# A change to a kernel

A Trainium2 kernel in raw Bass for eight cores. Each change is traced through the code before it is run; then its result is given, and at the end why.

## The inputs

From the reference program:

~~~python
D_MODEL = 1024
BATCH = 16
SEQ = 2048
DEPTH = 1
HEAD_DIM = 64
HEADS_PER_GROUP = 8
DILATED_GROUPS = ((128, 1), (512, 4), (2048, 16))
N_ATTN_HEADS = HEADS_PER_GROUP * len(DILATED_GROUPS)
ATTN_QKV_WIDTH = N_ATTN_HEADS * HEAD_DIM
ATTN_OUT_WIDTH = HEADS_PER_GROUP * HEAD_DIM
N_FOURIER_GROUPS = 4
FOURIER_GROUP_DIM = 128
FOURIER_WIDTH = N_FOURIER_GROUPS * FOURIER_GROUP_DIM
D_FF = 4 * D_MODEL
NUM_BUCKETS = 32
REL_MAX_DISTANCE = 1024
Q_OFF = 0
K_OFF = Q_OFF + ATTN_QKV_WIDTH
V_OFF = K_OFF + ATTN_QKV_WIDTH
F_OFF = V_OFF + ATTN_QKV_WIDTH
GA_OFF = F_OFF + FOURIER_WIDTH
GF_OFF = GA_OFF + D_MODEL
IN_WIDTH = GF_OFF + D_MODEL
DEEPNORM_ALPHA = (2 * DEPTH) ** 0.25
DEEPNORM_BETA = (8 * DEPTH) ** -0.25
LN_EPS = 1e-5
NEG_INF = -1e30
def setup_inputs(seed: int = 0) -> dict:
    key = jax.random.key(seed)
    ks = jax.random.split(key, 16)
    f32 = jnp.float32
    nrm = lambda k, shape, scale: jax.random.normal(k, shape, f32) * scale
    return {
        "x": nrm(ks[0], (BATCH, SEQ, D_MODEL), 1.0),
        "rel_bias": nrm(ks[1], (NUM_BUCKETS, N_ATTN_HEADS), 0.1),
        "w_in": nrm(ks[2], (DEPTH, D_MODEL, IN_WIDTH), D_MODEL ** -0.5),
        "w_fourier_out": nrm(ks[3], (DEPTH, FOURIER_WIDTH, D_MODEL), DEEPNORM_BETA * FOURIER_WIDTH ** -0.5),
        "w_attn_out": nrm(ks[4], (DEPTH, ATTN_OUT_WIDTH, D_MODEL), DEEPNORM_BETA * ATTN_OUT_WIDTH ** -0.5),
        "w_out": nrm(ks[5], (DEPTH, D_MODEL, D_MODEL), DEEPNORM_BETA * D_MODEL ** -0.5),
        "ln1_g": 1.0 + nrm(ks[6], (DEPTH, D_MODEL), 0.02),
        "ln1_b": nrm(ks[7], (DEPTH, D_MODEL), 0.02),
        "w_up": nrm(ks[8], (DEPTH, D_MODEL, D_FF), D_MODEL ** -0.5),
        "b_up": nrm(ks[9], (DEPTH, D_FF), 0.02),
        "w_down": nrm(ks[10], (DEPTH, D_FF, D_MODEL), DEEPNORM_BETA * D_FF ** -0.5),
        "b_down": nrm(ks[11], (DEPTH, D_MODEL), 0.02),
        "ln2_g": 1.0 + nrm(ks[12], (DEPTH, D_MODEL), 0.02),
        "ln2_b": nrm(ks[13], (DEPTH, D_MODEL), 0.02),
    }
~~~

## The kernel

This version passes the check below. Parts that the changes do not touch are left out, as marked.

~~~python
import numpy as np
import ml_dtypes
import concourse.bass as bass
import concourse.mybir as mybir
from concourse.bass_utils import run_bass_kernel_spmd
F32 = mybir.dt.float32
BF16 = mybir.dt.bfloat16
AF = mybir.ActivationFunctionType
ALU = mybir.AluOpType
NCORES = 8
S = 2048
D = 1024
NSEQ = 2
DFF = 4096
ALPHA = 2.0 ** 0.25
EPS = 1e-5
NEG = -30000.0
GROUPS = ((128, 1), (512, 4), (2048, 16))
POOL_BYTES = 207 * 1024 + 768
TOT = 200704
class Res:
    __slots__ = ("name", "writers", "readers", "inherit", "excl")
    def __init__(self, name, inherit=(), excl=False):
        self.name = name
        self.excl = excl
        self.writers = []
        self.readers = []
        self.inherit = list(inherit)
class Op:
    __slots__ = ("eng", "fn", "deps", "dma", "sem", "val", "signal", "idx")
class KB:
    ENGS = ("pe", "act", "dve", "pool", "sp")
    def __init__(self, nc):
        self.nc = nc
        self.ops = {e: [] for e in self.ENGS}
        self.n = 0
        self.ndma = 0
        self.NDMASEM = 16
        self.nsw = 0
        self.dma_last = [None] * self.NDMASEM
        self.dma_cnt = [0] * self.NDMASEM
        self.out_dmas = []
    def op(self, eng, fn, reads=(), writes=(), dma=False, is_out=False, after=()):
        o = Op()
        o.eng, o.fn, o.dma, o.signal, o.idx = eng, fn, dma, False, self.n
        self.n += 1
        deps = list(after)
        for r in reads:
            deps += r.inherit
            deps += r.writers
            if r.excl:
                deps += [q for q in r.readers if q.eng != eng]
        for r in writes:
            deps += r.inherit
            deps += r.writers
            deps += r.readers
        if dma and eng == "pool":
            o.sem, o.val = ("sw", self.nsw), 16
            self.nsw += 1
            o.signal = True
        elif dma:
            j = self.ndma % self.NDMASEM
            self.ndma += 1
            if self.dma_last[j] is not None:
                deps.append(self.dma_last[j])
            self.dma_cnt[j] += 1
            o.sem, o.val = j, 16 * self.dma_cnt[j]
            self.dma_last[j] = o
            o.signal = True
        else:
            o.sem, o.val = None, None
        seen = set()
        o.deps = []
        for d in deps:
            if d.idx in seen or d is o:
                continue
            seen.add(d.idx)
            if d.eng == "pe" and eng == "pe" and not d.dma:
                continue
            o.deps.append(d)
            d.signal = True
        for r in reads:
            r.readers.append(o)
        for r in writes:
            r.writers = [o]
            r.readers = []
            r.inherit = []
        self.ops[eng].append(o)
        if is_out:
            self.out_dmas.append(o)
        return o
    def emit(self):
        nc = self.nc
        esem = {e: nc.alloc_semaphore("s_" + e) for e in self.ENGS}
        dsem = {j: nc.alloc_semaphore("d_%d" % j) for j in range(self.NDMASEM)}
        for j in range(self.nsw):
            dsem[("sw", j)] = nc.alloc_semaphore("w_%d" % j)
# ... lines 98 to 128 left out
            def _(eng):
                run("sp", eng)
            @block.scalar
            def _(eng):
                run("act", eng)
            @block.vector
            def _(eng):
                run("dve", eng)
            @block.gpsimd
            def _(eng):
                run("pool", eng)
            @block.tensor
            def _(eng):
                run("pe", eng)
class Mem:
    def __init__(self, nc):
        self.pool = nc.alloc_sbuf_tensor("pool", [128, POOL_BYTES // 4], F32)
        self.regions = []
    def at(self, name, start, nbytes, nres=1):
# ... lines 148 to 166 left out
        return rs
    def free(self, *names):
        for nm in names:
            hit = [reg for reg in self.regions if reg[4] == nm and reg[3]]
            assert len(hit) == 1, nm
            hit[0][3] = False
    def view(self, off, dtype, shape, parts=128, p0=0):
        n = 1
        for s_ in shape:
# ... lines 176 to 188 left out
def t5_buckets(rel):
    half = 16
    ret = np.where(rel > 0, half, 0)
    n = np.abs(rel)
    max_exact = half // 2
    n_f = np.maximum(n, 1).astype(np.float32)
    large = max_exact + (np.log(n_f / max_exact) / np.log(1024 / max_exact) * (half - max_exact)).astype(np.int32)
    large = np.minimum(large, half - 1)
    return (ret + np.where(n < max_exact, n, large)).astype(np.int32)
def build(debug=None, nseq=NSEQ):
    nc = bass.Bass("TRN2", target_bir_lowering=False)
    kb = KB(nc)
    mem = Mem(nc)
    def din(name, shape, dt=F32):
        return nc.dram_tensor(name, list(shape), dt, kind="ExternalInput").ap()
# ... lines 204 to 222 left out
    out_d = nc.dram_tensor("out", [NSEQ, S, D], F32, kind="ExternalOutput").ap()
    dbg_d = None
    if debug is not None:
        dbg_d = nc.dram_tensor("dbg", list(debug[1]), debug[2], kind="ExternalOutput").ap()
    banks = [nc.alloc_psum_tensor("bank%d" % i, [128, 512], F32) for i in range(8)]
    bres = [Res("bank%d" % i, excl=True) for i in range(8)]
    bank_free = list(range(8))
    def next_bank():
        i = bank_free.pop(0)
        return banks[i], bres[i]
    def bfree(br):
        i = bres.index(br)
        assert i not in bank_free
        bank_free.append(i)
    cur = [0]
    def const(name, dtype, shape, nres=1):
        n = 1
        for s_ in shape:
            n *= s_
        nb = (n * (4 if dtype == F32 else 2) + 31) // 32 * 32
        off = cur[0]
        cur[0] += nb
        return mem.view(off, dtype, shape), mem.at(name, off, nb, nres)
    identb, identb_r = const("identb", BF16, [128])
    ccsc, ccsc_r = const("ccsc", BF16, [128])
    alt, alt_r = const("alt", BF16, [2])
# ... lines 249 to 252 left out
    BASE = cur[0]
    assert BASE + TOT <= POOL_BYTES, BASE
    def place(s, name, dtype, shape, off, parts=128, nres=1):
        n = 1
        for s_ in shape:
            n *= s_
        nb = n * (4 if dtype == F32 else 2)
        assert off + nb <= TOT, name
        a = BASE + (off if s % 2 == 0 else TOT - off - nb)
        return mem.view(a, dtype, shape, parts), mem.at(name, a, nb, nres)
    def dma(eng, out, in_, reads=(), writes=(), is_out=False, after=()):
        return kb.op(eng, lambda e: e.dma_start(out=out, in_=in_), reads, writes, dma=True, is_out=is_out, after=after)
    dma("sp", identb, identb_d, writes=identb_r)
# ... lines 266 to 269 left out
    BUP = 40
    evac_rr = [0]
    def evac_copy(out, in_, reads, writes, scale=None, eng=None):
        if eng is None:
            eng = ("act", "dve")[evac_rr[0] % 2]
            evac_rr[0] += 1
        if eng == "act":
            if scale is None:
                return kb.op("act", lambda e: e.activation(out=out, in_=in_, func=AF.Copy), reads, writes)
            return kb.op("act", lambda e: e.activation(out=out, in_=in_, func=AF.Copy, scale=scale), reads, writes)
        if scale is None:
            return kb.op("dve", lambda e: e.tensor_copy(out=out, in_=in_), reads, writes)
        return kb.op("dve", lambda e: e.tensor_scalar(out=out, in0=in_, scalar1=scale, scalar2=None, op0=ALU.mult),
                     reads, writes)
    def mm(out, lhsT, rhs, start, stop, reads, writes, skip=False):
        if skip:
            return kb.op("pe", lambda e: e.matmul(out, lhsT, rhs, start=start, stop=stop, skip_group_check=True),
                         reads, writes)
        return kb.op("pe", lambda e: e.matmul(out, lhsT, rhs, start=start, stop=stop), reads, writes)
    class Ring:
        def __init__(self, n, nbuf, load):
            self.n, self.nbuf, self.load, self.nxt = n, nbuf, load, 0
        def need(self, k):
            lim = min(self.n - 1, k + self.nbuf - 1)
            while self.nxt <= lim:
                self.load(self.nxt, self.nxt % self.nbuf)
                self.nxt += 1
    wout_s = nc.dram_tensor("wout_s", [128, 8 * D], BF16).ap()
    wup_s = nc.dram_tensor("wup_s", [8, 128, 8 * 512], BF16).ap()
    wdn_s = nc.dram_tensor("wdn_s", [8, 128, 32 * 128], BF16).ap()
# ... lines 300 to 304 left out
    cast_jobs += [(wdn_s[i], wdn_d[i].rearrange("p c n -> p (c n)"), [wdn_sr[i]]) for i in range(8)]
    def emit_scratch_casts(n):
        for _ in range(n):
            if cast_jobs:
                o_, i_, r_ = cast_jobs.pop(0)
                dma("pool", o_, i_, writes=r_)
    den_s = nc.dram_tensor("den_s", [1, 2 * S], F32).ap()
    rden_s = nc.dram_tensor("rden_s", [1, 2 * S], F32).ap()
# ... lines 313 to 316 left out
    def finish_debug(ap, rs):
        dma("sp", dbg_d, ap, reads=rs, is_out=True)
        raise _Stop()
# ... lines 320 to 329 left out
        def load_x(tq, h0, h1, res):
            dma("pool", q.xT[:, :, tq * 512 + h0:tq * 512 + h1], xt_d[s, tq][:, :, h0:h1], after=q.gate, writes=res)
        def load_tab(k, b):
            n = 256 if pairs[k][1] == 2 else 1024
            dma("pool", q.tab[:, b, 0:n], tab_d[k][:, 0:n], after=q.gate, writes=[q.tab_r[b]])
# ... lines 335 to 349 left out
    if True:
        def run_seq(s):
# ... lines 352 to 356 left out
            def xr_of(tq):
                return [xT_r[0], xT_r[4]] if tq == 0 else [xT_r[tq]]
            Vs = [place(s, "V%d" % g, BF16, [16, 8, 65], 82944 + 16640 * g) for g in range(3)]
            def ones_col(g):
                kb.op("dve", lambda e: e.memset(Vs[g][0][:, :, :, 64:65], 1.0), writes=Vs[g][1])
# ... lines 362 to 372 left out
                            def ev(bk=bk, br=br, dc=dc):
                                v = bk[:, :].rearrange("p (j n) -> p j n", j=4)
                                evac_copy(wfc[:, dc, 0:256].rearrange("p (j n) -> p j n", j=4),
                                          v[:, :, 0:64], [br], [wfc_r[dc]], eng="act")
                                evac_copy(wfc[:, dc, 256:260].unsqueeze(2), v[:, :, 64:65], [br], [wfc_r[dc]],
                                          eng="act")
                                evac_copy(wfc[:, dc, 260:516].rearrange("p (j n) -> p j n", j=4)[:, :, 1:64],
                                          v[:, :, 65:128], [br], [wfc_r[dc]], eng="act")
                                bfree(br)
# ... lines 382 to 384 left out
            def v_chunk(g, d, nkc, c):
                for _ in v_chunk_steps(g, d, nkc, c, None):
                    pass
# ... lines 388 to 405 left out
                        def ev(bk=bk, br=br):
                            evac_copy(Vs[g][0][:, c, :, 0:64], bk[:, :].rearrange("p (h e) -> p h e", h=8), [br],
                                      Vs[g][1], eng=eng)
                            bfree(br)
# ... lines 410 to 428 left out
                        def ev(dst=dst, src=src, bk=bk, br=br, which=which):
                            evac_copy(dst, src, [br], [qk_r[wb * 2 + which]],
                                      scale=(0.125 if which == 0 else None), eng=eng)
                            bfree(br)
# ... lines 433 to 437 left out
            def run_late():
                for fn in late:
                    fn()
                late.clear()
# ... lines 442 to 453 left out
            def tab_exp(k):
                n = 256 if pairs[k][1] == 2 else 1024
                kb.op("act", lambda e: e.activation(out=tab[:, k % 3, 0:n], in_=tab[:, k % 3, 0:n], func=AF.Exp),
                      [tab_r[k % 3]], [tab_r[k % 3]])
# ... lines 458 to 464 left out
            PT_r = PTa_r + PTb_r
            rbc, rbc_r = place(s, "rbc", F32, [2, S], 165632, parts=64)
            rd, rd_r = place(s, "rd", F32, [32], 182016)
            if s > 0:
# ... lines 469 to 471 left out
            accs = [(acc0, acc0_r), None]
            def norm_dma(pp_):
                acc, acc_r = accs[pp_ % 2]
                dma("sp", den_s, acc[64:65, :, :].rearrange("o e t -> o (e t)"), reads=acc_r, writes=den_sr)
                dma("sp", rd, den_s.rearrange("o (p j) -> (o p) j", j=32), reads=den_sr, writes=rd_r)
            def norm_rec():
                kb.op("dve", lambda e: e.reciprocal(out=rd, in_=rd), rd_r, rd_r)
                dma("sp", rden_s.rearrange("o (p j) -> (o p) j", j=32), rd, reads=rd_r, writes=rden_sr)
                return dma("sp", rbc.rearrange("p e t -> p (e t)"), rden_s.to_broadcast([64, 2 * S]), reads=rden_sr, writes=rbc_r)
            def norm_mul(pp_, part=None):
                acc, acc_r = accs[pp_ % 2]
                attnT, attnT_r = attn_t
                for tq in range(4) if part is None else (part,):
                    for e2 in range(2):
                        cs = slice(tq * 512, (tq + 1) * 512)
                        kb.op("dve", (lambda cs, e2: lambda e: e.tensor_tensor(
                            out=attnT[64 * e2:64 * e2 + 64, pp_, cs], in0=acc[0:64, e2, cs], in1=rbc[:, e2, cs],
                            op=ALU.mult))(cs, e2), [acc_r[e2]] + rbc_r, [attnT_r[pp_ if pp_ < 3 else 3 + tq]])
            pt_cnt = [0]
            pending_norm = None
            def proj_steps(k, eng=None):
                wqk_ring.need(k)
                for which in range(2):
                    for tq in range(4):
                        for _ in proj_block(k, which, tq, eng):
                            yield
            def v_steps(g, eng=None):
                d = GROUPS[g][1]
                wv_ring.need(g)
                ones_col(g)
                for c in range(16):
                    for _ in v_chunk_steps(g, d, S // d // 128, c, eng):
                        yield
            H = S // 2
            def fold(c):
                b = c % 2
                lo = 1 if c == 0 else 0
                x0 = xT[:, :, 128 * c + lo:128 * c + 128]
                x1 = xT[:, :, S - 128 * c - lo:S - 128 * c - 128:-1]
                for eo, op in ((0, ALU.add), (1, ALU.subtract)):
                    kb.op("dve", (lambda b, lo, x0, x1, eo, op: lambda e: e.tensor_tensor(
                        out=xeo[:, b, eo, :, lo:128], in0=x0, in1=x1, op=op))(b, lo, x0, x1, eo, op),
                        xT_r, [xeo_r[b]])
                if c == 0:
                    kb.op("dve", lambda e: e.tensor_copy(out=xeo[:, 0, 0, :, 0:1], in_=xT[:, :, 0:1]), xT_r, [xeo_r[0]])
                    kb.op("dve", lambda e: e.memset(xeo[:, 0, 1, :, 0:1], 0.0), (), [xeo_r[0]])
            def ab_steps():
                for c in range(8):
                    for eo, n0, n1 in ((0, 0, 260), (1, 260, 516)):
                        if len(bank_free) < 2:
                            run_late()
                        bk, br = next_bank()
                        for dc in range(8):
                            mm(bk[:, 0:n1 - n0], xeo[:, c % 2, eo, dc, :], wfc[:, dc, n0:n1], dc == 0, dc == 7,
                               [xeo_r[c % 2], wfc_r[dc]], [br])
                            if dc == 7:
                                def ev(bk=bk, br=br, c=c, eo=eo, n0=n0, n1=n1):
                                    evac_copy(AB[:, c, n0:n1], bk[:, 0:n1 - n0], [br], [AB_r[2 * c + eo]], eng="act")
                                    bfree(br)
                                    if eo == 1 and c + 2 < 8:
                                        fold(c + 2)
                                late.append(ev)
                            yield
                bk, br = next_bank()
                a1024, a1024_r = fx["a1024"]
                for dc in range(8):
                    mm(bk[0:1, 0:260], xT[:, dc, H:H + 1], wfc[:, dc, 0:260], dc == 0, dc == 7, xT_r + [wfc_r[dc]], [br])
                    if dc == 7:
                        def ev2(bk=bk, br=br):
                            evac_copy(a1024, bk[0:1, 0:260], [br], a1024_r, eng="act")
                            bfree(br)
                        late.append(ev2)
                    yield
            def dense_for(k):
                if k < 2:
                    for _ in v_steps(k + 1, "act"):
                        yield
                if k + 1 < len(pairs):
                    for _ in proj_steps(k + 1, "act"):
                        yield
                if k == 11:
                    for _ in ab_steps():
                        yield
                if s == 0 and k in (2, 3):
                    for _ in range(16):
                        next(wfc_gen, None)
                        yield
            wfc_gen = wfc_steps() if s == 0 else iter(())
            fx = {}
            NDENSE = [192, 192] + [80 if s == 0 else 64] * 2 + [64] * 7 + [144]
            AB, AB_r = place(s, "AB", BF16, [8, 516], 182144, nres=16)
            xeo, xeo_r = place(s, "xeo", BF16, [2, 2, 8, 128], 190400, nres=2)
            for pair_i, (pp, g) in enumerate(pairs):
                if True:
                    win, d = GROUPS[g]
                    L = S // d
                    nkc = L // 128
                    wb = pair_i % 2
                    def make_head(e2, g=g, d=d, L=L, nkc=nkc, pp=pp, wb=wb, ts=pair_i % 3, fresh=pair_i % 3 == 0):
                        hg = 2 * pp + e2
                        b0 = 64 * e2
# ... lines 573 to 587 left out
                        def emit_qk(bi):
                            run_late()
                            bk, br = next_bank()
                            sbanks[bi] = (bk, br)
                            first = True
                            for (c, q0, w, j0, bank_i, bcol) in visits:
                                if bank_i != bi:
                                    continue
                                mm(bk[:, bcol:bcol + w], kT[:, c * 128:(c + 1) * 128], qT[:, q0:q0 + w],
                                   first, False, qkres, [br], skip=True)
                                first = False
                                yield
                        def emit_exp(bi, pb):
                            bk, br = sbanks.pop(bi)
                            vs = [v for v in visits if v[4] == bi]
# ... lines 603 to 627 left out
                        cur = [0, 0, None]
                        def emit_pv(bi, pb, pend):
                            for pc in pieces:
                                if pc[0] == bi:
                                    queue.append(pc + (pb,))
                            while cur[0] < 4:
# ... lines 634 to 670 left out
                                cur[1], cur[2] = 0, None
                        return nb, emit_qk, emit_exp, emit_pv
                    heads = [make_head(0), make_head(1)]
                    items = [(hd, bi) for bi in range(heads[0][0]) for hd in heads]
                    def qk_pair(ii):
                        gens = [it[0][1](it[1]) for it in items[ii:ii + 2]]
                        while gens:
                            for gn in list(gens):
                                if next(gn, 0) == 0:
                                    gens.remove(gn)
                    qk_pair(0)
                    dense = dense_for(pair_i)
                    per = NDENSE[pair_i] // len(items)
                    if pair_i >= 1:
                        emit_scratch_casts(1)
                    tab_ring.need(pair_i)
                    if pair_i == 10:
                        mem.free("V2")
                        fx["dft0"] = place(s, "dft0", BF16, [2, 8, 512], 116224, nres=2)
                    if pair_i == 11:
                        mem.free("V1", "acc0", "wqk")
                        fx["dft1"] = place(s, "dft1", BF16, [2, 8, 512], 99584, nres=2)
                        c1024, c1024_r = place(s, "c1024", BF16, [S], 149248, parts=1)
                        a1024, a1024_r = place(s, "a1024", BF16, [260], 153344, parts=1)
                        fx["a1024"] = (a1024, a1024_r)
                        dma("sp", c1024, c1024_d, writes=c1024_r)
                        wao, wao_r = place(s, "wao", BF16, [4, D], 65536)
                        dma("pool", wao, wao_d, writes=wao_r)
                    if pair_i >= 10:
                        tb, tb_r = fx["dft%d" % (pair_i - 10)]
                        for k in range(2):
                            dma("sp", tb[:, k], dft_d[pair_i - 10, k], writes=[tb_r[k]])
                    pend = []
                    last = None
                    for ii, it in enumerate(items):
                        pb = pt_cnt[0] % 5
                        pt_cnt[0] += 1
                        it[0][2](it[1], pb)
                        for fn in late:
                            fn()
                        late.clear()
                        for mfn in pend:
                            mfn()
                        pend = []
                        if ii == 4 and pair_i + 1 < len(pairs):
                            tab_exp(pair_i + 1)
                        if pending_norm is not None and pair_i % 3 == 0 and ii == len(items) - 2:
                            norm_rec()
                        if pending_norm is not None and pair_i % 3 == 1 and ii >= len(items) - 4:
                            norm_mul(pending_norm, ii - len(items) + 4)
                            if ii == len(items) - 1:
                                pending_norm = None
                        if pair_i == 10 and ii in (8, 10):
                            fold((ii - 8) // 2)
                        if ii % 2 == 0 and ii + 2 < len(items):
                            qk_pair(ii + 2)
                        for _ in range(per):
                            next(dense, None)
                        if last is not None:
                            last[0][0][3](last[0][1], last[1], pend)
                        last = (it, pb)
                    for _ in dense:
                        pass
# ... lines 734 to 739 left out
                    if s == 0 and pair_i == 3:
# ... lines 741 to 743 left out
                        attn_t = place(s, "attnT", BF16, [4, S], 49152, nres=7)
                    if pair_i == 2:
                        mem.free("wv")
                        accs[1] = place(s, "acc1", F32, [2, S], 32768, parts=65, nres=2)
                if pair_i % 3 == 2:
                    norm_dma(pp)
                    pending_norm = pp
            mem.free("tab", "PT", "PT2", "V0", "qk")
            attnT, attnT_r = attn_t
            wfo, wfo_r = place(s, "wfo", BF16, [4, D], 73728)
            wgs = [place(s, "wgA", BF16, [2, 8, 128], 145152, nres=2)]
            def load_wg(k, b):
                dma("pool", wgs[b][0], wg_d.rearrange("(a c) p k n -> c p a k n", a=2)[k], writes=wgs[b][1])
            load_wg(0, 0)
            psb, psb_r = place(s, "psb", F32, [4, 512], 132864, nres=4)
            nyq, nyq_r = place(s, "nyq", BF16, [S], 141056, parts=4, nres=2)
            reft, reft_r = place(s, "reft", BF16, [4, S], 81920, nres=8)
            AEr = AB_r[0::2]
            AOr = AB_r[1::2]
            msl = ((0, 128), (128, 256), (256, 260))
            for kt in range(2):
                k0 = kt * 512
                pb = [next_bank() for _ in range(3)]
                dftb, dftb_r = fx["dft%d" % kt]
                for c in range(8):
                    for m in range(3):
                        a, z = msl[m]
                        mm(pb[m][0][0:z - a, :], AB[:, c, a:z], dftb[:, 0, c, :], c == 0, False,
                           [AEr[c], dftb_r[0]], [pb[m][1]])
                for m in range(3):
                    a, z = msl[m]
                    mm(pb[m][0][0:z - a, :], a1024[0:1, a:z], c1024[0:1, k0:k0 + 512], False, True,
                       a1024_r + c1024_r, [pb[m][1]])
                if kt == 0:
                    bkh, brh = next_bank()
                    for c in range(9):
                        for m in range(3):
                            a, z = msl[m]
                            if c < 8:
                                mm(bkh[0:z - a, m:m + 1], AB[:, c, a:z], alt[:, 0:1], c == 0 and m == 0, False,
                                   [AEr[c]] + alt_r, [brh], skip=True)
                            else:
                                mm(bkh[0:z - a, m:m + 1], a1024[0:1, a:z], c1024[0:1, H:H + 1], False, True,
                                   a1024_r + c1024_r, [brh], skip=True)
                    evac_copy(nyq[:, H:H + 1], bkh[0:4, 2:3], [brh], [nyq_r[1]], eng="act")
                    for ch in range(4):
                        evac_copy(reft[:, ch, H:H + 1], bkh[:, ch % 2:ch % 2 + 1], [brh], [reft_r[2 * ch + 1]], eng="act")
                    bfree(brh)
                    dma("pool", wfo, wfo_d, after=[norm_rec()], writes=wfo_r)
                qb = [next_bank() for _ in range(2)]
                for c in range(8):
                    for m in range(2):
                        mm(qb[m][0][:, :], AB[:, c, 260 + 128 * m:388 + 128 * m], dftb[:, 1, c, :], c == 0, c == 7,
                           [AOr[c], dftb_r[1]], [qb[m][1]])
                bk, br = pb[2]
                lo = 1 if kt == 0 else 0
                mir = slice(S - k0 - lo, S - k0 - 512, -1)
                evac_copy(nyq[:, k0:k0 + 512], bk[0:4, :], [br], [nyq_r[kt]], eng="act")
                evac_copy(nyq[:, mir], bk[0:4, lo:512], [br], [nyq_r[kt]], eng="act")
                bfree(br)
                for m in range(2):
                    sb_ = 2 * kt + m
                    evac_copy(psb[:, sb_, :], pb[m][0][:, :], [pb[m][1]], [psb_r[sb_]], eng="act")
                    bfree(pb[m][1])
                for m in range(2):
                    sb_ = 2 * kt + m
                    for (ch, sgn, sgm) in ((m, ALU.add, ALU.subtract), (2 + m, ALU.subtract, ALU.add)):
                        kb.op("dve", (lambda ch, sgn, sb_, m, k0, qb: lambda e: e.tensor_tensor(
                            out=reft[:, ch, k0:k0 + 512], in0=psb[:, sb_, :], in1=qb[m][0][:, :], op=sgn))(
                            ch, sgn, sb_, m, k0, qb), [psb_r[sb_], qb[m][1]], [reft_r[2 * ch + kt]])
                        kb.op("dve", (lambda ch, sgm, sb_, m, mir, lo, qb: lambda e: e.tensor_tensor(
                            out=reft[:, ch, mir], in0=psb[:, sb_, lo:512], in1=qb[m][0][:, lo:512], op=sgm))(
                            ch, sgm, sb_, m, mir, lo, qb), [psb_r[sb_], qb[m][1]], [reft_r[2 * ch + kt]])
                    bfree(qb[m][1])
                for m in range(2):
                    for cs in ((slice(0, 512), slice(S - 510, S)) if kt == 0 else (slice(512, S - 510),)):
                        dma("sp", reft[0:128:64, 2 + m, cs], nyq[2 * m:2 * m + 2, cs], reads=nyq_r if kt else [nyq_r[0]],
                            writes=[reft_r[4 + 2 * m + kt]])
                if kt == 0:
                    norm_mul(pending_norm)
                    mem.free("acc1", "rbc", "rd")
            mem.free("xeo", "AB", "c1024", "a1024", "psb", "nyq", "dft0", "dft1")
            if debug is not None and debug[0] == "reft" and s == 0:
                finish_debug(reft, reft_r)
            mergedT, mergedT_r = place(s, "mergedT", BF16, [8, S], 167936, nres=11)
            wout, wout_r = place(s, "wout", BF16, [8, D], 151552)
            wup, wup_r = place(s, "wup", BF16, [2, 8, 512], 102400, nres=2)
            dma("sp", wout, wout_s, reads=wout_sr, writes=wout_r)
            wup_ring = Ring(32, 2, lambda k, b: dma("sp", wup[:, b], wup_s[k % 8], reads=[wup_sr[k % 8]],
                                                    writes=[wup_r[b]]))
            wup_ring.need(0)
# ... lines 835 to 844 left out
            def Rt(tq, sub):
                a_, r_ = Rs[tq % 2]
                return a_[:, sub, :], [r_[sub]]
# ... lines 848 to 853 left out
            def ln_half(src, sb, half, rs):
                kb.op("dve", lambda e: e.bn_stats(out=st[:, sb, half * 6:half * 6 + 6], in_=src), rs, [st_r[sb]])
            def ln_fin(sb):
                kb.op("dve", lambda e: e.bn_aggr(
                    out=st[:, sb, 12:14], in_=st[:, sb, 0:12].rearrange("p (a b) -> p a b", a=2)),
                    [st_r[sb]], [st_r[sb]])
                kb.op("dve", lambda e: e.tensor_scalar(
                    out=st[:, sb, 13:14], in0=st[:, sb, 13:14], scalar1=EPS, scalar2=None, op0=ALU.add),
                    [st_r[sb]], [st_r[sb]])
                kb.op("pool", lambda e: e.tensor_tensor(
                    out=st[:, sb, 14:15], in0=st[:, sb, 13:14], in1=mhalf[:, 0:1], op=ALU.pow),
                    [st_r[sb]] + mhalf_r, [st_r[sb]])
            def nbias(sb):
                kb.op("dve", lambda e: e.scalar_tensor_tensor(
                    out=st[:, sb, 15:16], in0=st[:, sb, 12:13], scalar=-1.0, in1=st[:, sb, 14:15],
                    op0=ALU.mult, op1=ALU.mult), [st_r[sb]], [st_r[sb]])
# ... lines 870 to 892 left out
            def ln1_h(tq, sub):
                R, Rr = Rt(tq, sub)
                sb = (tq % 2) * 4 + sub
                kb.op("dve", lambda e: e.scalar_tensor_tensor(
                    out=hb[:, sub, :], in0=R[:, :], scalar=st[:, sb, 14:15], in1=vb1, op0=ALU.mult, op1=ALU.add),
                    Rr + [st_r[sb]] + vb1_r, [hb_r[sub]])
            def ln1_R(tq, sub):
                R, Rr = Rt(tq, sub)
                sb = (tq % 2) * 4 + sub
                kb.op("act", lambda e: e.activation(
                    out=R[:, :], in_=R[:, :], func=AF.Copy, scale=st[:, sb, 14:15]), Rr + [st_r[sb]], Rr)
                kb.op("dve", lambda e: e.scalar_tensor_tensor(
                    out=R[:, :], in0=R[:, :], scalar=ALPHA, in1=vecb[:, VC], op0=ALU.mult, op1=ALU.add),
                    Rr + [vecb_r[VC]], Rr)
            def ln1_tr(tq, sub):
                bk, br = next_bank()
                bt = bk[:, :].bitcast(BF16).rearrange("p (c t) -> p c t", c=8)
                for dc in range(8):
                    kb.op("pe", (lambda dc: lambda e: e.transpose(
                        bt[:, dc, :], hb[:, sub, dc * 128:(dc + 1) * 128], identb))(dc), [hb_r[sub]] + identb_r, [br])
                evac_copy(h1T[:, :, sub * 128:(sub + 1) * 128], bt, [br], h1T_r, eng="act")
                bfree(br)
            def ln2_sub(tq, sub):
                ln2_stats(tq, sub)
                ln2_norm(tq, sub, 512)
            def ln2_stats(tq, sub):
                R, Rr = Rt(tq, sub)
                ln_half(R[:, 512:1024], 8 + sub, 1, Rr)
                ln_fin(8 + sub)
            def ln2_norm(tq, sub, w):
# ... lines 923 to 930 left out
                kb.op("dve", lambda e: e.scalar_tensor_tensor(
                    out=R[:, 0:w], in0=R[:, 0:w], scalar=st[:, 8 + sb, 14:15], in1=vecb[:, VB2, 0:w],
                    op0=ALU.mult, op1=ALU.add), [Rr[0], st_r[8 + sb], vecb_r[VB2]], Rr)
                kb.op("act", lambda e: e.activation(
                    out=R[:, w:1024], in_=R[:, w:1024], func=AF.Identity,
                    scale=st[:, 8 + sb, 14:15], bias=st[:, 8 + sb, 15:16]), [Rr[0], st_r[8 + sb]], Rr)
                kb.op("pool", lambda e: e.tensor_tensor(
                    out=R[:, w:1024], in0=R[:, w:1024], in1=vecb[:, VG2, w:1024], op=ALU.mult),
                    [Rr[0], vecb_r[VG2]], Rr)
                kb.op("pool", lambda e: e.tensor_tensor(
                    out=R[:, w:1024], in0=R[:, w:1024], in1=vecb[:, VB2, w:1024], op=ALU.add),
                    [Rr[0], vecb_r[VB2]], Rr)
                stores.append((lambda dst, srcap, rs: lambda: dma("sp", dst, srcap, reads=rs, is_out=True))(
                    out_d[s, tok, :], R[:, :], Rr))
            for dc in range(8):
                wg_ring.need(dc)
                emit_scratch_casts(1)
                wgt, wgt_r = wgs[dc % 2]
                if dc == 7:
                    mem.free("wgA")
                    Rs.append(place(s, "R0", F32, [4, D], 135168, nres=4))
                def gates(tq):
                    cs = slice(tq * 512, (tq + 1) * 512)
                    gbuf = (dc * 4 + tq) % 2
                    for af in range(2):
                        bk, br = next_bank()
                        for kc in range(8):
                            mm(bk[:, :], wgt[:, af, kc, :], xT[:, kc, cs], kc == 0, kc == 7,
                               xr_of(tq) + [wgt_r[af]], [br])
                        kb.op("act", (lambda bk, gbuf, af: lambda e: e.activation(
                            out=gts[:, gbuf, af, :], in_=bk[:, :], func=AF.Sigmoid))(bk, gbuf, af),
                            [br], [gts_r[gbuf * 2 + af]])
                        bfree(br)
# ... lines 964 to 1008 left out
            def load_vecb():
                for q in range(3):
                    dma("sp", vecb[:, q], vecb_d[:, 2 + q, :], writes=[vecb_r[q]])
                kb.op("dve", lambda e: e.scalar_tensor_tensor(
                    out=vecb[:, VC], in0=vb1, scalar=ALPHA, in1=vecb[:, VC], op0=ALU.mult, op1=ALU.add),
                    vb1_r + [vecb_r[VC]], [vecb_r[VC]])
            def up_fg(tq, fg):
                k = tq * 8 + fg
                wup_ring.need(k)
                ub = k % 2
                for j in range(4):
                    fc = fg * 4 + j
                    bk, br = next_bank()
                    for dc in range(8):
                        mm(bk[:, :], wup[:, ub, dc, j * 128:(j + 1) * 128], h1T[:, dc, :], dc == 0, dc == 7,
                           h1T_r + [wup_r[ub]], [br])
                    rb = fc % 2
                    kb.op("dve", (lambda bk, rb, fc: lambda e: e.tensor_scalar(
                        out=rr[:, rb, :], in0=bk[:, :], scalar1=pvec[:, BUP + fc:BUP + fc + 1], scalar2=0.0,
                        op0=ALU.add, op1=ALU.max))(bk, rb, fc), [br] + pvec_r, [rr_r[rb]])
                    bfree(br)
                    kb.op("act", (lambda rb, fc: lambda e: e.activation(
                        out=hidT[:, fc, :], in_=rr[:, rb, :], func=AF.Square))(rb, fc), [rr_r[rb]], [hidT_r[fc]])
# ... lines 1032 to 1064 left out
                def one(sub, fi):
                    fc = q * 8 + fi
                    bk, br = dbank[sub]
                    mm(bk[:, :], hidT[:, fc, sub * 128:(sub + 1) * 128], wdn[:, db, fi, :], fc == 0, fc == 31,
                       [hidT_r[fc], wdn_r[db]], [br])
# ... lines 1070 to 1089 left out
            def pull_next():
                if s + 1 < nseq:
                    nxt_q[s + 1].gate = [kb.ops["pe"][-1]]
                    nxt_q[s + 1].jobs.pop(0)()
# ... lines 1094 to 1103 left out
            load_vecb()
            for tq in range(4):
                for fg in range(8):
                    up_fg(tq, fg)
                    if tq == 0 and fg < 4:
                        ln1_R(0, fg)
                    if tq == 3 and fg == 4 and s + 1 == nseq:
                        wx, wx_r = place(s, "wdnx", BF16, [2, 8, 512], 184320, nres=2)
                        for q in range(2):
                            dma("sp", wx[:, q], wdn_s[4 + q], reads=[wdn_sr[4 + q]], writes=[wx_r[q]])
                            wdx.append((wx[:, q], wx_r[q]))
                    if tq > 0 and 2 <= fg < 6:
                        stores.pop(0)()
                    if tq > 0 and fg < 4:
                        ln2_sub(tq - 1, fg)
                    if tq == 3 and fg in (1, 3, 5, 7):
                        pull_next()
                for dc in range(8):
# ... lines 1122 to 1154 left out
def host_inputs(x, rel_bias, w_in, w_fourier_out, w_attn_out, w_out, ln1_g, ln1_b, w_up, b_up, w_down, b_down,
# ... lines 1156 to 1158 left out
    Q, K_, V_, F_, GA, GF = 0, 1536, 3072, 4608, 5120, 6144
    def tile_w(w):
        return np.ascontiguousarray(w.reshape(8, 128, -1).transpose(1, 0, 2))
# ... lines 1162 to 1183 left out
    for k in range(12):
        pp_ = k // 3
        g = k % 3 if pp_ < 3 else 2 - k % 3
        d = GROUPS[g][1]
        bk = t5_buckets(rel * d)
        for e2 in range(2):
# ... lines 1190 to 1192 left out
            else:
                tab[k, :, 512 * e2:512 * e2 + 512] = np.tile(t_, (1, 2))
    n = np.arange(S, dtype=np.int64)
    ang = 2.0 * np.pi * ((n[:, None] * n[None, :]) % S).astype(np.float64) / S
    cs = np.stack([np.cos(ang), np.sin(ang)]) / np.sqrt(S)
    c1024 = np.ascontiguousarray(cs[0, S // 2:S // 2 + 1, :]).astype(ml_dtypes.bfloat16)
    dft = cs[:, :S // 2, :S // 2].reshape(2, 8, 128, 2, 512).transpose(3, 0, 2, 1, 4)
    alt = np.repeat(cs[0, :128, S // 2:S // 2 + 1], 2, axis=1).astype(ml_dtypes.bfloat16)
# ... lines 1201 to 1206 left out
    def pp(v):
        return np.asarray(v, f32).reshape(-1, 128).T
# ... lines 1209 to 1215 left out
_CACHE = {}
# ... lines 1217 to 1237 left out
~~~

## The check

Each version is built for the chip and then run in the instruction-level simulator with its race detector on. The run must end, and the outputs must be finite and agree with the reference within bounds. A version can fail by a data race, a semaphore race, a deadlock, NaN or inf, wrong values, a read of memory that it has not written, or a refusal by the build. The simulator fills memory that was never written with NaN and refuses most reads of bytes that still belong to an earlier tile.

## Change 1, to the kernel above

~~~diff
--- before.py
+++ after.py
@@ -478,11 +478,13 @@
                 kb.op("dve", lambda e: e.reciprocal(out=rd, in_=rd), rd_r, rd_r)
                 dma("sp", rden_s.rearrange("o (p j) -> (o p) j", j=32), rd, reads=rd_r, writes=rden_sr)
                 return dma("sp", rbc.rearrange("p e t -> p (e t)"), rden_s.to_broadcast([64, 2 * S]), reads=rden_sr, writes=rbc_r)
-            def norm_mul(pp_, part=None):
+            def norm_mul(pp_, parts=range(8)):
                 acc, acc_r = accs[pp_ % 2]
                 attnT, attnT_r = attn_t
-                for tq in range(4) if part is None else (part,):
+                for tq in range(4):
                     for e2 in range(2):
+                        if 2 * tq + e2 not in parts:
+                            continue
                         cs = slice(tq * 512, (tq + 1) * 512)
                         kb.op("dve", (lambda cs, e2: lambda e: e.tensor_tensor(
                             out=attnT[64 * e2:64 * e2 + 64, pp_, cs], in0=acc[0:64, e2, cs], in1=rbc[:, e2, cs],
@@ -526,7 +528,10 @@
                                [xeo_r[c % 2], wfc_r[dc]], [br])
                             if dc == 7:
                                 def ev(bk=bk, br=br, c=c, eo=eo, n0=n0, n1=n1):
-                                    evac_copy(AB[:, c, n0:n1], bk[:, 0:n1 - n0], [br], [AB_r[2 * c + eo]], eng="act")
+                                    n2 = min(n1, 256) if eo == 0 else n1
+                                    evac_copy(AB[:, c, n0:n2], bk[:, 0:n2 - n0], [br], [AB_r[2 * c + eo]], eng="act")
+                                    if eo == 0:
+                                        evac_copy(ABn[:, c, 0:97:32], bk[:, 256:260], [br], [AB_r[2 * c]], eng="act")
                                     bfree(br)
                                     if eo == 1 and c + 2 < 8:
                                         fold(c + 2)
@@ -538,7 +543,8 @@
                     mm(bk[0:1, 0:260], xT[:, dc, H:H + 1], wfc[:, dc, 0:260], dc == 0, dc == 7, xT_r + [wfc_r[dc]], [br])
                     if dc == 7:
                         def ev2(bk=bk, br=br):
-                            evac_copy(a1024, bk[0:1, 0:260], [br], a1024_r, eng="act")
+                            evac_copy(a1024[:, 0:256], bk[0:1, 0:256], [br], a1024_r, eng="act")
+                            evac_copy(a1024[:, 256:353:32], bk[0:1, 256:260], [br], a1024_r, eng="act")
                             bfree(br)
                         late.append(ev2)
                     yield
@@ -681,7 +687,7 @@
                     qk_pair(0)
                     dense = dense_for(pair_i)
                     per = NDENSE[pair_i] // len(items)
-                    if pair_i >= 1:
+                    if 1 <= pair_i <= 8:
                         emit_scratch_casts(1)
                     tab_ring.need(pair_i)
                     if pair_i == 10:
@@ -691,7 +697,10 @@
                         mem.free("V1", "acc0", "wqk")
                         fx["dft1"] = place(s, "dft1", BF16, [2, 8, 512], 99584, nres=2)
                         c1024, c1024_r = place(s, "c1024", BF16, [S], 149248, parts=1)
-                        a1024, a1024_r = place(s, "a1024", BF16, [260], 153344, parts=1)
+                        a1024, a1024_r = place(s, "a1024", BF16, [384], 153344, parts=1)
+                        ABn, ABn_r = place(s, "ABn", BF16, [8, 128], 154112)
+                        kb.op("pool", lambda e: e.memset(a1024, 0.0), writes=a1024_r)
+                        kb.op("pool", lambda e: e.memset(ABn, 0.0), writes=ABn_r + AB_r[0::2])
                         fx["a1024"] = (a1024, a1024_r)
                         dma("sp", c1024, c1024_d, writes=c1024_r)
                         wao, wao_r = place(s, "wao", BF16, [4, D], 65536)
@@ -716,12 +725,15 @@
                             tab_exp(pair_i + 1)
                         if pending_norm is not None and pair_i % 3 == 0 and ii == len(items) - 2:
                             norm_rec()
-                        if pending_norm is not None and pair_i % 3 == 1 and ii >= len(items) - 4:
-                            norm_mul(pending_norm, ii - len(items) + 4)
-                            if ii == len(items) - 1:
+                        nm = {1: (9, 11, 13, 15), 2: (0, 1, 2, 3)}.get(pair_i % 3, ())
+                        if pair_i >= 10:
+                            nm = (8, 9, 10, 11, 12, 13, 14, 15) if pair_i == 10 else ()
+                        if pending_norm is not None and ii in nm:
+                            norm_mul(pending_norm, [nm.index(ii) + (4 if pair_i % 3 == 2 else 0)])
+                            if ii == nm[-1] and (pair_i % 3 == 2 or pair_i == 10):
                                 pending_norm = None
-                        if pair_i == 10 and ii in (8, 10):
-                            fold((ii - 8) // 2)
+                        if pair_i == 10 and ii in (2, 6):
+                            fold((ii - 2) // 4)
                         if ii % 2 == 0 and ii + 2 < len(items):
                             qk_pair(ii + 2)
                         for _ in range(per):
@@ -756,11 +768,12 @@
                 dma("pool", wgs[b][0], wg_d.rearrange("(a c) p k n -> c p a k n", a=2)[k], writes=wgs[b][1])
             load_wg(0, 0)
             psb, psb_r = place(s, "psb", F32, [4, 512], 132864, nres=4)
-            nyq, nyq_r = place(s, "nyq", BF16, [S], 141056, parts=4, nres=2)
             reft, reft_r = place(s, "reft", BF16, [4, S], 81920, nres=8)
             AEr = AB_r[0::2]
             AOr = AB_r[1::2]
-            msl = ((0, 128), (128, 256), (256, 260))
+            msl = ((0, 128), (128, 256), (256, 353))
+            def ABm(c, m):
+                return ABn[:, c, 0:97] if m == 2 else AB[:, c, 128 * m:128 * m + 128]
             for kt in range(2):
                 k0 = kt * 512
                 pb = [next_bank() for _ in range(3)]
@@ -768,7 +781,7 @@
                 for c in range(8):
                     for m in range(3):
                         a, z = msl[m]
-                        mm(pb[m][0][0:z - a, :], AB[:, c, a:z], dftb[:, 0, c, :], c == 0, False,
+                        mm(pb[m][0][0:z - a, :], ABm(c, m), dftb[:, 0, c, :], c == 0, False,
                            [AEr[c], dftb_r[0]], [pb[m][1]])
                 for m in range(3):
                     a, z = msl[m]
@@ -780,14 +793,16 @@
                         for m in range(3):
                             a, z = msl[m]
                             if c < 8:
-                                mm(bkh[0:z - a, m:m + 1], AB[:, c, a:z], alt[:, 0:1], c == 0 and m == 0, False,
+                                mm(bkh[0:z - a, m:m + 1], ABm(c, m), alt[:, 0:1], c == 0 and m == 0, False,
                                    [AEr[c]] + alt_r, [brh], skip=True)
                             else:
                                 mm(bkh[0:z - a, m:m + 1], a1024[0:1, a:z], c1024[0:1, H:H + 1], False, True,
                                    a1024_r + c1024_r, [brh], skip=True)
-                    evac_copy(nyq[:, H:H + 1], bkh[0:4, 2:3], [brh], [nyq_r[1]], eng="act")
                     for ch in range(4):
                         evac_copy(reft[:, ch, H:H + 1], bkh[:, ch % 2:ch % 2 + 1], [brh], [reft_r[2 * ch + 1]], eng="act")
+                    for i in range(4):
+                        evac_copy(reft[64 * (i % 2):64 * (i % 2) + 1, 2 + i // 2, H:H + 1], bkh[32 * i:32 * i + 1, 2:3],
+                                  [brh], [reft_r[5 + 2 * (i // 2)]], eng="act")
                     bfree(brh)
                     dma("pool", wfo, wfo_d, after=[norm_rec()], writes=wfo_r)
                 qb = [next_bank() for _ in range(2)]
@@ -795,34 +810,35 @@
                     for m in range(2):
                         mm(qb[m][0][:, :], AB[:, c, 260 + 128 * m:388 + 128 * m], dftb[:, 1, c, :], c == 0, c == 7,
                            [AOr[c], dftb_r[1]], [qb[m][1]])
-                bk, br = pb[2]
                 lo = 1 if kt == 0 else 0
                 mir = slice(S - k0 - lo, S - k0 - 512, -1)
-                evac_copy(nyq[:, k0:k0 + 512], bk[0:4, :], [br], [nyq_r[kt]], eng="act")
-                evac_copy(nyq[:, mir], bk[0:4, lo:512], [br], [nyq_r[kt]], eng="act")
-                bfree(br)
                 for m in range(2):
                     sb_ = 2 * kt + m
                     evac_copy(psb[:, sb_, :], pb[m][0][:, :], [pb[m][1]], [psb_r[sb_]], eng="act")
                     bfree(pb[m][1])
-                for m in range(2):
-                    sb_ = 2 * kt + m
-                    for (ch, sgn, sgm) in ((m, ALU.add, ALU.subtract), (2 + m, ALU.subtract, ALU.add)):
+                for up in range(2):
+                    sgn, sgm = ((ALU.add, ALU.subtract), (ALU.subtract, ALU.add))[up]
+                    for m in range(2):
+                        sb_ = 2 * kt + m
+                        ch = 2 * up + m
                         kb.op("dve", (lambda ch, sgn, sb_, m, k0, qb: lambda e: e.tensor_tensor(
                             out=reft[:, ch, k0:k0 + 512], in0=psb[:, sb_, :], in1=qb[m][0][:, :], op=sgn))(
                             ch, sgn, sb_, m, k0, qb), [psb_r[sb_], qb[m][1]], [reft_r[2 * ch + kt]])
                         kb.op("dve", (lambda ch, sgm, sb_, m, mir, lo, qb: lambda e: e.tensor_tensor(
                             out=reft[:, ch, mir], in0=psb[:, sb_, lo:512], in1=qb[m][0][:, lo:512], op=sgm))(
                             ch, sgm, sb_, m, mir, lo, qb), [psb_r[sb_], qb[m][1]], [reft_r[2 * ch + kt]])
-                    bfree(qb[m][1])
-                for m in range(2):
-                    for cs in ((slice(0, 512), slice(S - 510, S)) if kt == 0 else (slice(512, S - 510),)):
-                        dma("sp", reft[0:128:64, 2 + m, cs], nyq[2 * m:2 * m + 2, cs], reads=nyq_r if kt else [nyq_r[0]],
-                            writes=[reft_r[4 + 2 * m + kt]])
+                        if up == 0:
+                            for h in range(2):
+                                i = 2 * m + h
+                                evac_copy(psb[64 * h:64 * h + 1, sb_, :], pb[2][0][32 * i:32 * i + 1, :], [pb[2][1]],
+                                          [psb_r[sb_]], eng="act")
+                        else:
+                            bfree(qb[m][1])
+                bfree(pb[2][1])
                 if kt == 0:
                     norm_mul(pending_norm)
                     mem.free("acc1", "rbc", "rd")
-            mem.free("xeo", "AB", "c1024", "a1024", "psb", "nyq", "dft0", "dft1")
+            mem.free("xeo", "AB", "ABn", "c1024", "a1024", "psb", "dft0", "dft1")
             if debug is not None and debug[0] == "reft" and s == 0:
                 finish_debug(reft, reft_r)
             mergedT, mergedT_r = place(s, "mergedT", BF16, [8, S], 167936, nres=11)
@@ -944,7 +960,8 @@
                     out_d[s, tok, :], R[:, :], Rr))
             for dc in range(8):
                 wg_ring.need(dc)
-                emit_scratch_casts(1)
+                if dc > 0:
+                    emit_scratch_casts(1)
                 wgt, wgt_r = wgs[dc % 2]
                 if dc == 7:
                     mem.free("wgA")
@@ -1107,6 +1124,8 @@
                     up_fg(tq, fg)
                     if tq == 0 and fg < 4:
                         ln1_R(0, fg)
+                    if tq == 0 and fg in (0, 2):
+                        emit_scratch_casts(1)
                     if tq == 3 and fg == 4 and s + 1 == nseq:
                         wx, wx_r = place(s, "wdnx", BF16, [2, 8, 512], 184320, nres=2)
                         for q in range(2):
~~~

### Trace

1. Hunks in order.
 - `norm_mul` takes `parts`, numbered `2 * tq + e2`, 0 to 7. It touches attnT, acc and rbc.
 - `ev` sends the last four even columns to `ABn[:, c, 0:97:32]` instead of AB 256:260.
 - `ev2` sends them to `a1024[:, 256:353:32]`.
 - Scratch casts are limited to pairs 1 to 8.
 - a1024 grows to 384 elements, ABn [8, 128] is placed at 154112, and two Pool memsets are added.
 - The norm schedule is the table `nm`, and the folds of pair 10 move to ii 2 and 6.
 - nyq goes. `msl[2]` is (256, 353), and `ABm` picks the stationary operand.
 - The Nyquist point at H is copied by ACT straight into reft.
 - The psb/qb loop is reordered with ACT copies into psb rows 0 and 64. The two nyq DMAs and the nyq copies go.
 - The free list swaps nyq for ABn.
 - The casts skip dc 0 and gain two at tq 0, fg 0 and 2.

2. Norm parts. Pair 4 (`pair_i % 3 == 1`) gives indices 0 to 3 at ii 9, 11, 13, 15. Pair 5 gives 4 to 7 at ii 0 to 3, then `pending_norm = None`, and `pending_norm = pp`, behind `norm_dma` of pair 5, sets it again after the items. Pair 10 takes ii 8 to 15, parts 0 to 7, with offset 0, and clears at 15. Pair 11 has `()`. All eight parts run once, and rbc is rewritten only by `norm_rec` near the end of pair 6. acc0 is written again in pair 6, after pair 5. The acc0 free at pair 11 comes after pair 10's parts. The last call uses `range(8)`.

3. Do pairs 4, 7 and 10 have 16 items, so that ii 15 exists? make_head is partly left out. These pairs have d = 4, L = 512 and four key chunks per residue, sixteen in all. The table is tiled as 2 x 256 columns per head, so two chunks per 512-column bank give 8 banks and 16 items over two heads. The dense budget fits: `v_steps` plus `proj_steps` is 128 + 64 = 192 = 12 x 16 for pair 1, which is the same group. A tight packing of 3584 columns would give 7 banks and lose part 3 in pairs 4 and 7, and parts 6 and 7 in pair 10. The table layout and the budget speak for 8, though the deciding line is not printed. Pair 5 has 16 chunks of 128 columns, so 4 banks and 8 items, and ii 0 to 3 exist.

4. Space of the new tiles. c1024 is 149248 + 4096 = 153344. a1024 is 768 bytes, to 154112. ABn is 8 x 128 x 2 = 2048 bytes, to 156160. rbc starts at 165632. The freed acc0 is 16384 bytes. Its offset is left out, but 165632 - 16384 = 149248, exactly where c1024 was already placed. wgA ends at 149248, psb at 141056 and reft at 98304. Nothing printed meets ABn before the free, and odd s mirrors all of it.

5. Who writes ABn before its read? The memset writes `ABn_r + AB_r[0::2]`. The first ACT copy of chunk c writes `AB_r[2 * c]`, so it waits for the memset. The second copy (into ABn) depends on the first. The matmuls read `AEr[c]`, whose writer is that second copy. Columns 1 to 31 and the other gaps up to 96 hold the memset's zeros. For a1024, `ev2` writes `a1024_r` after its memset. AB 256:260 is now unwritten, but readers take 0:256 through `ABm` and from 260 on for qb. The `ABn` name is bound at pair 11 before `ab_steps` runs, and each `run_seq` call has its own cell for the late lambdas.

6. Is the reuse of ABn ordered? Its own resource holds only the memset, so the PE reads are not listed there. wout is placed at 151552, 16384 bytes, to 167936, which covers ABn. It also overlaps c1024 and a1024, whose resources hold the kt = 1 matmuls `a1024[0:1, a:z]` with `c1024`. Those are issued after all `ABm` matmuls of kt = 1. By the Trainium skill's TensorE page, matmuls start and complete in program order, so a wait on the later one covers the ABn reads. The gap in bookkeeping is closed by that neighbour, on both mirror sides.

7. Matmul shapes. m = 2 has 353 - 256 = 97 stationary columns and output rows 0 to 96. `a1024[0:1, 256:353]` is also 97. In bkh only c = 0, m = 0 has start. It writes 128 rows, so the bits of all four quadrants are cleared, and m = 1, 2 overwrite first and then accumulate. The skill's PSUM page states exactly that zero region. Rows 32i of column 2 are therefore complete after c = 8.

8. Nyquist at H. Formerly nyq row 2m + h went to partition 64h of channel 2 + m. Now i goes to partition `64 * (i % 2)`, channel `2 + i // 2`, which is the same map. The resource is `reft_r[5 + 2 * (i // 2)]`, the one the channel-wide copy wrote just before, so the overwrite is ordered. Later DVE writes: kt = 0 covers 0..511 and 2047..1537; kt = 1 covers 512..1023 and 1536..1025. H = 1024 stays. The start partitions are 0, 32, 64, 96 for input and 0, 64 for output.

9. The reordered loop. With up = 0, channels 0 and 1 read the original psb. Then ACT copies pb[2] row 32i into psb row 64h, writing `psb_r[sb_]`, so it waits for both DVE readers. With up = 1 DVE reads psb after ACT and computes psb - qb and, mirrored, psb + qb. Does qb rows 0 and 64 spoil the value? They come from AB columns 260 + 64j, that is wfc columns 260 + 64j. The printed evacuation writes only `[:, :, 1:64]` there. wfc_steps is partly left out, so the fill of index 0 is not seen. Channels 0 and 1 already add the same qb rows into reft rows 0 and 64 without a later overwrite, and those are the zero-frequency rows, which have no sine part. The passing values therefore need zeros there, so the new rows equal pb[2], and the mirror uses the same `lo:512`.

10. Banks. kt = 0 holds 3 + 1, frees bkh, then adds 2: five at the peak. pb[2] is freed after the loop, and qb in the `else` arm after its last op. Reuse waits on readers through the bank resource. The two removed DMAs carried waits for nyq only. Merge readers still see reft writers by channel and kt, with column 1537 under kt = 0, as DVE already had it.

11. Casts. The old slots were 11 + 8 = 19. The new ones are 8 + 7 + 2 = 17. The wdn list is 8. wup_s has 8 blocks and wout_s one, which makes 17, although lines 300 to 304 are left out. With wout and wup ahead of wdn, eight casts precede `wup_ring.need(0)`, which reads blocks 0 and 1. wup 7 is cast at dc 1, wdn 0 to 5 by dc 7, wdn 6 and 7 at fg 0 and 2, before the down loop of tq 0. Splitting wout would leave one undone. A single `wout_s` DMA reading `wout_sr` suggests one job.

12. Folds at ii 2 and 6 of pair 10 write xeo, placed before the pair loop. xT is already in use, and the readers come in pair 11. The Pool memsets wait only on earlier recorded ops, so no cycle can form.

13. Weighing. No fault was found. The riskiest access is ABn, tracked under AB's resources. Its fill is closed by `writes=ABn_r + AB_r[0::2]`, and its reuse by the a1024 and c1024 matmuls that wout inherits. What remains is the unseen bank count of the d = 4 pairs and the exact cast list. The forecast is that the version passes.

Verdict before the run: it passes the check (chance of passing: 86 in 100).

### Result

The version passed the check. It also gave the right result on a Trainium2 chip.

## Why change 1 passed

A near version failed with a data race:

~~~text
RaceCondition: Single-core race (core 0)
READ(pool) without proper synchronization with prior op WRITE(pool) which is Pool instruction #46, but this READ is only synchronized with Pool instructions through #4.
Prior Instruction I-13597 :  PL Memset out=[dt.bfloat16@pool_set+81616:[[106368, 1], [1, 384]]] mode=Const constant=0  update:S[s_pool]++1
Current Instruction I-8891 : DVE TensorTensor out=[dt.bfloat16@pool_set+34640:[[106368, 64], [1, 512]]] in=[dt.float32@pool_set+40808:[[53184, 64], [1, 512]], dt.float32@pool_set+44904:[[53184, 64], [1, 512]]] op=AluOpType.mult  update:S[s_dve]++1
  Fil
~~~

From that version to this one:

~~~diff
--- before.py
+++ after.py
@@ -726,12 +726,11 @@
                         if pending_norm is not None and pair_i % 3 == 0 and ii == len(items) - 2:
                             norm_rec()
-                        if pending_norm is not None and pair_i % 3 == 1 and ii in (9, 11, 13, 15):
-                            norm_mul(pending_norm, [(ii - 9) // 2])
-                        if pending_norm is not None and pair_i % 3 == 2:
-                            nm = [1, 3, 5, 7] if pair_i == 11 else [0, 1, 2, 3]
-                            if ii in nm:
-                                norm_mul(pending_norm, [4 + nm.index(ii)])
-                                if ii == nm[-1]:
-                                    pending_norm = None
+                        nm = {1: (9, 11, 13, 15), 2: (0, 1, 2, 3)}.get(pair_i % 3, ())
+                        if pair_i >= 10:
+                            nm = (8, 9, 10, 11, 12, 13, 14, 15) if pair_i == 10 else ()
+                        if pending_norm is not None and ii in nm:
+                            norm_mul(pending_norm, [nm.index(ii) + (4 if pair_i % 3 == 2 else 0)])
+                            if ii == nm[-1] and (pair_i % 3 == 2 or pair_i == 10):
+                                pending_norm = None
                         if pair_i == 10 and ii in (2, 6):
                             fold((ii - 2) // 4)
~~~

The easiest place to break was the life of acc0. At pair 11, `mem.free("V1", "acc0", "wqk")` releases it, and a1024 (offset 153344) and ABn (154112) are placed on its bytes and cleared by Pool memsets. An acc0 read recorded later still names `acc_r[e2]`, which does not hold the new tiles' writers. So `op` adds no wait on the memsets, and the read may find their zeros instead of acc0's data.

The near version did that. Its `nm = [1, 3, 5, 7] if pair_i == 11` ran parts 4 to 7 after the free. Taking the message's offsets as elements, the memset of 384 starts at byte 163232, and the DVE input at 40808 * 4 = 163232. That is acc0's e2 = 0, tq = 2 slice, so part 4, first run at ii 1. The output offset fits attnT with pp = 2, tq = 2. The DVE read was synchronized with Pool only through #4, and the memset is #46.

Here `nm = (8, 9, 10, 11, 12, 13, 14, 15) if pair_i == 10 else ()` issues all eight parts in pair 10, and `pair_i == 10` clears `pending_norm` at ii 15. No acc0 read follows the free. The rule of last read before free comes from `op`; the race comes from the message.

The trace in hindsight. The forecast was right. Step 2 decided it: "The acc0 free at pair 11 comes after pair 10's parts."

Step 2 is false where it says rbc "is rewritten only by `norm_rec` near the end of pair 6". `norm_rec` runs in pairs 3, 6 and 9 and again at kt = 0. The pair 10 parts read the rbc of pair 9, so the conclusion stands.

Steps 1 and 10 are false where they count two removed nyq DMAs: the removed loop issued four at kt = 0 and two at kt = 1. Step 10 is also false that they waited for nyq only, since `writes=[reft_r[4 + 2 * m + kt]]` made them wait for the earlier reft writers too. Neither slip changes the forecast.

Step 13 named ABn's tracking as the riskiest access; the near run broke on a1024 over acc0, which step 2 had closed.

Steps 3, 9 and 11 rested on left-out lines. The pass settles that ii 15 is reached in the d = 4 pairs, that the zero-frequency rows come out right, and that 17 cast slots suffice.

To carry over. When a change moves reads of a tile across pairs, or puts new tiles on its bytes, check in this kernel that its last read is recorded before its `mem.free`, since `op` gives a later read through the old name no wait on the new writers.
